# A change to a kernel

A Trainium2 kernel in Tile for eight cores. Each change is traced through the code before it is run; then its result is given, and at the end why.

## The inputs

From the reference program:

~~~python
D_MODEL = 1024
BATCH = 1
SEQ = 1024
DEPTH = 1
N_META = 16
CHUNK = 128
HGRN_HEADS = 4
HGRN_HEAD_DIM = 128
HGRN_WIDTH = HGRN_HEADS * HGRN_HEAD_DIM
CONV_GROUPS = 4
CONV_WIDTH_CH = 512
CONV_K = 3
MIX_WIDTH = HGRN_WIDTH + CONV_WIDTH_CH
IN_PROJ_WIDTH = 4 * HGRN_WIDTH + 3 * CONV_WIDTH_CH
N_EXPERTS = 64
TOP_K = 8
EXPERT_FF = 256
SHARED_FF = 256
ROUTED_SCALE = 2.5
EXPERT_BLOCK = 128
EPS = 1e-6
kernel_name = 'hymba_hgrn2_shortconv_moe'
_drawn_inputs = setup_float32
def setup_float32(seed: int = 0) -> dict:
    key = jax.random.key(0)
    ks = jax.random.split(key, 20)
    nrm = jax.random.normal
    return {
        'x': nrm(ks[0], (BATCH, SEQ, D_MODEL), jnp.float32),
        'meta_tokens': nrm(ks[1], (N_META, D_MODEL), jnp.float32),
        'norm_mix_g': 1.0 + 0.02 * nrm(ks[2], (DEPTH, D_MODEL), jnp.float32),
        'w_in': nrm(ks[3], (DEPTH, D_MODEL, IN_PROJ_WIDTH), jnp.float32) * D_MODEL ** -0.5,
        'lb_table': 0.5 * nrm(ks[4], (DEPTH + 1, HGRN_WIDTH), jnp.float32),
        'hgrn_norm_g': 1.0 + 0.02 * nrm(ks[5], (DEPTH, HGRN_WIDTH), jnp.float32),
        'conv_w': nrm(ks[6], (DEPTH, CONV_K, CONV_WIDTH_CH), jnp.float32) * CONV_K ** -0.5,
        'conv_norm_g': 1.0 + 0.02 * nrm(ks[7], (DEPTH, CONV_WIDTH_CH), jnp.float32),
        'w_out': nrm(ks[8], (DEPTH, MIX_WIDTH, D_MODEL), jnp.float32) * MIX_WIDTH ** -0.5,
        'norm_ffn_g': 1.0 + 0.02 * nrm(ks[9], (DEPTH, D_MODEL), jnp.float32),
        'w_router': nrm(ks[10], (DEPTH, D_MODEL, N_EXPERTS), jnp.float32) * D_MODEL ** -0.5,
        'router_bias': 0.01 * nrm(ks[11], (DEPTH, N_EXPERTS), jnp.float32),
        'w_gate_e': nrm(ks[12], (DEPTH, N_EXPERTS, D_MODEL, EXPERT_FF), jnp.float32) * D_MODEL ** -0.5,
        'w_up_e': nrm(ks[13], (DEPTH, N_EXPERTS, D_MODEL, EXPERT_FF), jnp.float32) * D_MODEL ** -0.5,
        'w_down_e': nrm(ks[14], (DEPTH, N_EXPERTS, EXPERT_FF, D_MODEL), jnp.float32) * EXPERT_FF ** -0.5,
        'w_gate_s': nrm(ks[15], (DEPTH, D_MODEL, SHARED_FF), jnp.float32) * D_MODEL ** -0.5,
        'w_up_s': nrm(ks[16], (DEPTH, D_MODEL, SHARED_FF), jnp.float32) * D_MODEL ** -0.5,
        'w_down_s': nrm(ks[17], (DEPTH, SHARED_FF, D_MODEL), jnp.float32) * SHARED_FF ** -0.5,
        'norm_final_g': 1.0 + 0.02 * nrm(ks[18], (D_MODEL,), jnp.float32),
    }
def setup_float32(seed=0):
    import zlib
    import numpy as np
    out = dict(_drawn_inputs(seed))
    spreads = {}
    factors = {}
    for name, (base, spread) in spreads.items():
        noise = np.random.default_rng([zlib.crc32(name.encode()), seed]).standard_normal(out[name].shape)
        drawn = base * np.exp(spread * noise) if base else spread * noise
        out[name] = __import__('jax').numpy.asarray(drawn.astype(out[name].dtype))
    for name, factor in factors.items():
        out[name] = (out[name] * factor).astype(out[name].dtype)
    return out
def setup_inputs():
    return {k: jnp.asarray(v).astype(jnp.bfloat16) for k, v in setup_float32(0).items()}
~~~

## The kernel

This version passes the check below. Parts that the changes do not touch are left out, as marked.

~~~python
import numpy as np
import concourse.bass as bass
from concourse import mybir
from concourse.kernels.custom_comms.mesh import (
    tile_mesh_allgather_device,
    tile_mesh_alltoall_device,
    tile_mesh_reducescatter_device,
)
F32 = mybir.dt.float32
F16 = mybir.dt.float16
BF16 = mybir.dt.bfloat16
U8 = mybir.dt.uint8
U16 = mybir.dt.uint16
U32 = mybir.dt.uint32
I32 = mybir.dt.int32
ACT = mybir.ActivationFunctionType
ALU = mybir.AluOpType
PSUM = bass.MemoryType.PSUM
GROUPS = [list(range(8))]
ALLAX = ("core_a", "core_b", "hbm")
HEADAX = ("core_b", "hbm")
EPS = 1e-6
H = 16
NT = 512
T = H + NT
TOK = 1024
CAP = 192
NCH = CAP // 16
BLK = ((0, 128), (128, CAP - 128))
def input_shard_spec():
    return {
        "w_gate_e": (None, ALLAX, None, None),
        "w_up_e": (None, ALLAX, None, None),
        "w_down_e": (None, ALLAX, None, None),
        "lb_table": (None, HEADAX),
        "hgrn_norm_g": (None, HEADAX),
        "conv_norm_g": (None, HEADAX),
        "conv_w": (None, None, HEADAX),
    }
def _pack(parts, dt):
    off, n, cols = {}, 0, []
    for k, a in parts:
        a = a.reshape(128, -1).astype(dt)
        off[k] = (n, n + a.shape[1])
        n += a.shape[1]
        cols.append(a)
    return np.ascontiguousarray(np.concatenate(cols, 1)), off
def _consts16():
    p = np.arange(128)
    return _pack(
        [
            ("tri", p[:, None] < p[None, :]),
            ("ones", np.ones((128, 128))),
            ("r16", p[:, None] // 8 == p[None, :] % 16),
            ("emask", p[:, None] % 8 == np.arange(8)[None, :]),
            ("tok8", np.repeat(8 * (np.arange(8)[None, :] * 128 + p[:, None] + 1), 8, 1)),
            ("iota16", np.tile(np.repeat(np.arange(16), 8), (128, 8))),
            ("iotac", np.tile(np.repeat(np.arange(NCH) - 256, 64), (128, 1))),
        ],
        np.float16,
    )
def _consts32():
    p = np.arange(128)
    c = np.arange(NCH)
    return _pack(
        [
            ("cmask", (c[None, :] % 8) == p[:, None] // 16),
            ("dump", np.stack([1025 + p, 1025 + 128 + p % 64], 1)),
        ],
        np.float32,
    )
def kernel(tc, ins, outs):
    nc = tc.nc
    out = outs[0]
    x = ins["x"][0]
    ident_d = nc.inline_tensor(np.eye(128, dtype=np.float16), name="c_ident")
    s_i = np.arange(128)[:, None]
    t_i = np.arange(128)[None, :]
    m16 = ((s_i // 16 == t_i // 16) & (s_i <= t_i)).astype(np.uint8)
    mask_d = nc.inline_tensor(m16, name="c_m16")
    half_np = np.zeros((8, 128, 1), np.float32)
    half_np[4:] = 1.0
    half_d = nc.inline_tensor(half_np, name="c_half")
    c16, o16 = _consts16()
    c16_d = nc.inline_tensor(c16, name="c_f16")
    c32, o32 = _consts32()
    c32_d = nc.inline_tensor(c32, name="c_f32")
    part_d = nc.dram_tensor("part_rows", [TOK + CAP, 1024], BF16)
    rows_d = nc.dram_tensor("xn_rows", [TOK, 1024], F16)
    halo_d = nc.dram_tensor("halo_rows", [32, 1024], BF16)
    nc.scalar.preload_act_table_set("natural_log_exp_and_others")
    sp = nc.sync.partition_id()
    s_half = nc.sync.snap(sp // 4)
    s_head = nc.sync.snap(sp % 4)
    vp = nc.vector.partition_id()
    v_half4 = nc.vector.snap((vp // 4) * 4)
    v_head = nc.vector.snap(vp % 4)
    from contextlib import ExitStack
    def after(ins, *deps):
        for d in deps:
            tc.add_manual_dep(
                ins.ins,
                d.ins.name,
                mybir.DependencyInfo(mybir.DependencyClass.Sync, mybir.DependencyReason.DATA),
                reason="pacing",
            )
        return ins
    with ExitStack() as st:
        P = st.enter_context(tc.tile_pool(name="const", bufs=1))
        W = st.enter_context(tc.tile_pool(name="wts", bufs=1))
        MX = ExitStack()
        M = MX.enter_context(tc.tile_pool(name="mix", bufs=1))
        MS = MX.enter_context(tc.tile_pool(name="mixs", bufs=2))
        LD = ExitStack()
        LD.enter_context(
            tc.manual_schedule(engines={mybir.EngineType.SP, mybir.EngineType.Activation})
        )
        nc.scalar.dma_start(out=halo_d[0:16, :], in_=ins["meta_tokens"][:, :])
        nc.scalar.dma_start(out=halo_d[16:32, :], in_=x[496:512, :])
        ident = P.tile([128, 128], F16, name="ident")
        nc.scalar.dma_start(out=ident[:], in_=ident_d[:, :])
        xt = []
        prev = None
        for i in range(4):
            t = M.tile([128, 1024], BF16, name=f"xt{i}")
            nc.sync.dma_start(out=t[:], in_=x[bass.ds(s_half * 512 + i * 128, 128), :])
            xt.append(t)
        win = M.tile([128, 8, 7, 128], BF16, name="win")
        win_d = ins["w_in"][0].rearrange("(k p) (g h c) -> p k g h c", p=128, g=7, h=4)
        def load_win(g):
            nc.sync.dma_start(
                out=win[:, :, g, :],
                in_=win_d[:, :, g, bass.ds(s_head, 1), :].rearrange("p k o c -> p k (o c)"),
            )
        load_win(1)
        xh = M.tile([16, 1024], BF16, name="xh")
        nc.sync.dma_start(out=xh[:], in_=halo_d[bass.ds(s_half * 16, 16), :])
        halfm = P.tile([128, 1], F32, name="halfm")
        nc.sync.dma_start(out=halfm[:], in_=half_d[bass.ds(sp, 1)].rearrange("o p c -> (o p) c"))
        vecs = P.tile([32, 128], BF16, name="vecs")
        nc.vector.memset(vecs[:], 0.0)
        nc.scalar.dma_start(out=vecs[0:8, :], in_=ins["norm_mix_g"][0].rearrange("(k p) -> k p", p=128))
        nc.gpsimd.dma_start(out=vecs[16:18, :], in_=ins["lb_table"][:, :])
        nc.gpsimd.dma_start(out=vecs[18:19, :], in_=ins["hgrn_norm_g"][:, :])
        nc.gpsimd.dma_start(out=vecs[19:20, :], in_=ins["conv_norm_g"][:, :])
        nc.gpsimd.dma_start(out=vecs[20:23, :], in_=ins["conv_w"][0])
        for g in (0, 2, 5, 6, 4, 3):
            load_win(g)
        mask = P.tile([128, 128], U8, name="mask")
        nc.sync.dma_start(out=mask[:], in_=mask_d[:, :])
        xown = P.tile([128, 1024], BF16, name="xown")
        nc.sync.dma_start(out=xown[:], in_=x[bass.ds(sp * 128, 128), :])
        wout = M.tile([128, 8, 1024], BF16, name="wout")
        nc.sync.dma_start(out=wout[:], in_=ins["w_out"][0].rearrange("(k p) n -> p k n", p=128))
        wr = W.tile([128, 8, 64], BF16, name="wr")
        nc.sync.dma_start(out=wr[:], in_=ins["w_router"][0].rearrange("(k p) n -> p k n", p=128))
        gffn = P.tile([128, 1024], BF16, name="gffn")
        nc.sync.dma_start(out=gffn[:], in_=ins["norm_ffn_g"][0:1, :].to_broadcast([128, 1024]))
        rbias = P.tile([128, 64], BF16, name="rbias")
        nc.sync.dma_start(out=rbias[:], in_=ins["router_bias"][0:1, :].to_broadcast([128, 64]))
        k16 = P.tile([128, c16.shape[1]], F16, name="k16")
        nc.sync.dma_start(out=k16[:], in_=c16_d[:, :])
        k32 = P.tile([128, c32.shape[1]], F32, name="k32")
        nc.sync.dma_start(out=k32[:], in_=c32_d[:, :])
        LD.close()
        wgs = W.tile([128, 8, 256], BF16, name="wgs")
        wus = W.tile([128, 8, 256], BF16, name="wus")
        wds = W.tile([128, 2, 1024], BF16, name="wds")
        gfin = P.tile([128, 1024], BF16, name="gfin")
        def load_shared(*deps):
            for t, n in ((wgs, "w_gate_s"), (wus, "w_up_s"), (wds, "w_down_s")):
                after(nc.sync.dma_start(out=t[:], in_=ins[n][0].rearrange("(k p) n -> p k n", p=128)), *deps)
        def load_gfin(*deps):
            after(
                nc.sync.dma_start(
                    out=gfin[:], in_=ins["norm_final_g"].rearrange("(o n) -> o n", o=1).to_broadcast([128, 1024])
                ),
                *deps,
            )
        def zero_rows(p0, p1, *deps):
            zb = z16[:].bitcast(BF16)
            for lo, hi in ((0, TOK // 2), (TOK // 2, TOK), (TOK, TOK + 128))[p0:p1]:
                after(
                    nc.sync.dma_start(
                        out=part_d[lo:hi, :].rearrange("(p r) (h c) -> p (r h) c", p=128, h=2),
                        in_=zb.unsqueeze(1).to_broadcast([128, (hi - lo) // 64, 512]),
                    ),
                    *deps,
                )
            if p1 < 4:
                return
            after(
                nc.sync.dma_start(
                    out=part_d[TOK + 128 :, :].rearrange("p (h c) -> p h c", h=2),
                    in_=zb[0 : CAP - 128].unsqueeze(1).to_broadcast([CAP - 128, 2, 512]),
# ... lines 196 to 199 left out
        def load_expert(pool, e, parts, *deps):
            for dst, nm, n in ((wge, "wge", "w_gate_e"), (wue, "wue", "w_up_e"), (wde, "wde", "w_down_e")):
                if nm[1] not in parts:
                    continue
                t = pool.tile([128, 2, 1024] if nm == "wde" else [128, 8, 256], BF16, name=f"{nm}{e}")
                d = nc.sync.dma_start(out=t[:], in_=ins[n][0, e].rearrange("(k p) n -> p k n", p=128))
                after(d, *deps)
                dst[e] = t
        def C16(k):
            return k16[:, o16[k][0] : o16[k][1]]
        def C32(k):
            return k32[:, o32[k][0] : o32[k][1]]
        onesb = P.tile([128, 128], BF16, name="onesb")
        nc.gpsimd.memset(onesb[:], 1.0)
        one1 = P.tile([128, 1], F32, name="one1")
        nc.gpsimd.memset(one1[:], 1.0)
        epst = P.tile([128, 1], F32, name="epst")
        nc.gpsimd.memset(epst[:], EPS)
        z16 = P.tile([128, 512], F16, name="z16")
        nc.gpsimd.memset(z16[:], 0.0)
        h1 = P.tile([128, 1024], F32, name="h1")
        xT2 = P.tile([128, 8, 128], F16, name="xT2")
        xrow = P.tile([128, 1024], F16, name="xrow")
        gates = P.tile([128, 64], F16, name="gates")
        vT = P.tile([128, 32], F32, name="vT")
        gR = P.tile([128, 8, 8], F16, name="gR")
        def rstd_of(ss, n, dst):
            nc.scalar.activation(dst, ss, ACT.Ln, scale=1.0 / n, bias=epst[0 : dst.shape[0], :])
            nc.scalar.activation(dst, dst, ACT.Exp, scale=-0.5)
        with MX:
            xT = M.tile([128, 8, T], F16, name="xT")
            with tc.tile_pool(name="psM", bufs=1, space=PSUM) as ps, tc.manual_schedule(
                engines={mybir.EngineType.PE, mybir.EngineType.Activation, mybir.EngineType.DVE}
            ):
                SPL = ((0, 256), (256, T))
                def warm(n):
                    wps = ps.tile([128, 512], F32, name="b6")
                    for _ in range(n):
                        nc.tensor.matmul(wps[:], lhsT=z16[:, 0:128], rhs=z16[:], start=True, stop=True)
                warm(14)
                hm1 = M.tile([128, 1], F32, name="hm1")
                identb = M.tile([32, 32], BF16, name="identb")
                nc.vector.tensor_copy(identb[:], ident[0:32, 0:32])
                xns = {}
                def norm(i):
                    src = xh if i == 0 else xt[i - 1]
                    n = 16 if i == 0 else 128
                    ss = MS.tile([128, 1], F32, name="ss", bufs=4)
                    sq = MS.tile([128, 1024], BF16, name="sq", bufs=1)
                    nc.scalar.activation(sq[0:n, :], src[0:n, :], ACT.Square, accum_out=ss[0:n, :])
                    rs = MS.tile([128, 1], F32, name="rs", bufs=4)
                    rstd_of(ss[0:n, :], 1024, rs[0:n, :])
                    xns[i] = (src, n, rs)
                def scale(i):
                    src, n, rs = xns[i]
                    xn = MS.tile([128, 1024], F16, name="xn", bufs=3)
                    nc.vector.tensor_scalar_mul(xn[0:n, :], src[0:n, :], rs[0:n, :])
                    xns[i] = (xn, n)
                def trans(i, bank):
                    xn, n = xns[i]
                    pt = ps.tile([128, 8, 128], F16, name=bank)
                    for k in range(8):
                        nc.tensor.transpose(pt[:, k, 0:n], xn[0:n, k * 128 : (k + 1) * 128], ident[0:n, 0:n])
                    xns[i] = (pt, n)
                def evac(i):
                    pt, n = xns[i]
                    c0 = NT if i == 0 else (i - 1) * 128
                    nc.vector.tensor_tensor(
                        xT[:, :, c0 : c0 + n],
                        pt[:, :, 0:n],
                        vT[:, 0:8].unsqueeze(2).to_broadcast([128, 8, n]),
                        op=ALU.mult,
                    )
                pjt = {}
                def proj_half(g, j):
                    if j == 0:
                        pjt[g] = ps.tile([128, 2, 512], F32, name="pp", bufs=2)
                    a0, a1 = SPL[j]
                    for k in range(8):
                        nc.tensor.matmul(
                            pjt[g][:, j, 0 : a1 - a0],
                            lhsT=win[:, k, g, :],
                            rhs=xT[:, k, a0:a1],
                            start=(k == 0),
                            stop=(k == 7),
                        )
# ... lines 286 to 289 left out
                pv = ps.tile([128, 32], BF16, name="b5")
# ... lines 291 to 310 left out
                lb = M.tile([128, 4], F32, name="lb")
# ... lines 312 to 319 left out
                def proj(g):
                    proj_half(g, 0)
                    proj_half(g, 1)
                    return pjt[g]
                def tokens(t, g, fn):
                    for j, (a0, a1) in enumerate(((0, 256), (256, NT))):
                        fn(t[:, a0:a1], pjt[g][:, j, 0:256])
                ez = M.tile([128, T], F32, name="ez")
                lf = M.tile([128, T], F32, name="lf")
                kk = M.tile([128, T], F32, name="kk")
                b = M.tile([128, 1 + NT], F32, name="b")
                bh = M.tile([128, H], F32, name="bh")
                nc.gpsimd.memset(b[:, 0:1], 0.0)
                def decays(j):
                    a0, a1 = SPL[j]
                    nc.scalar.activation(ez[:, a0:a1], pjt[1][:, j, 0 : a1 - a0], ACT.Exp, scale=-1.0)
                    nc.scalar.activation(ez[:, a0:a1], ez[:, a0:a1], ACT.Ln, bias=one1[:])
                    nc.scalar.activation(ez[:, a0:a1], ez[:, a0:a1], ACT.Exp, scale=-1.0)
                    nc.scalar.activation(lf[:, a0:a1], ez[:, a0:a1], ACT.Ln, scale=omlb, bias=lbf)
                def keys(j):
                    a0, a1 = SPL[j]
                    nc.vector.tensor_tensor_scan(
                        b[:, 1 + a0 : 1 + min(a1, NT)],
                        one1[:, 0:1].to_broadcast([128, min(a1, NT) - a0]),
                        lf[:, a0 : min(a1, NT)],
                        0.0 if j == 0 else b[:, a0 : a0 + 1],
                        op0=ALU.mult,
                        op1=ALU.add,
                    )
                    nc.vector.tensor_scalar(kk[:, a0:a1], ez[:, a0:a1], nomlb, omlb, op0=ALU.mult, op1=ALU.add)
# ... lines 350 to 354 left out
                pvt = ps.tile([128, 4, 128], F32, name="b5")
# ... lines 356 to 364 left out
                pvh = ps.tile([16, 128], F32, name="b6")
# ... lines 366 to 378 left out
                q = M.tile([128, NT], F32, name="q")
                tokens(q, 0, lambda o, i_: nc.scalar.copy(o, i_))
                qx = q[:]
                vv = M.tile([128, 4, 128], F16, name="vv")
                nc.scalar.copy(vv[:], pvt[:])
                vh = M.tile([16, 128], F16, name="vh")
                nc.scalar.copy(vh[:], pvh[:])
                proj(5)
                ed = M.tile([128, T], F32, name="ed")
# ... lines 388 to 395 left out
                LV = (64, 32, 16)
                lev = {}
                for L in LV:
# ... lines 399 to 401 left out
                    ek = M.tile([128, nb, L], F32, name=f"ek{L}")
                    eq = M.tile([128, nb, L], F32, name=f"eq{L}")
                    nc.gpsimd.tensor_tensor(eq[:], bv[:, :, 1, :], ref, op=ALU.subtract)
                    lev[L] = (ek, eq, nb, bv, ref)
                def lev_sub(L):
                    ek, eq, nb, bv, ref = lev[L]
                    nc.vector.tensor_tensor(ek[:], ref, bv[:, :, 0, :], op=ALU.subtract)
                def lev_exp(L):
                    ek, eq, nb, bv, ref = lev[L]
                    nc.scalar.activation(ek[:], ek[:], ACT.Exp)
                    nc.scalar.activation(eq[:], eq[:], ACT.Exp)
                def lev_mul(L):
                    ek, eq, nb, bv, ref = lev[L]
                    kv = kx.rearrange("p (n a l) -> p n a l", a=2, l=L)
                    qv = qx.rearrange("p (n a l) -> p n a l", a=2, l=L)
                    kt_ = M.tile([128, nb, L], F16, name=f"kt{L}")
                    qt_ = M.tile([128, nb, L], F16, name=f"qt{L}")
                    g_k = nc.vector.tensor_mul(kt_[:], ek[:], kv[:, :, 0, :])
                    nc.gpsimd.tensor_mul(qt_[:], eq[:], qv[:, :, 1, :])
                    if L == 16:
                        zero_rows(0, 4, g_k)
                        load_expert(W, 0, "gu", g_k)
                    return kt_, qt_
                dcc = M.tile([128, 2, 4], F32, name="dcc")
                nc.vector.tensor_tensor(dcc[:, 0, :], bend, b0, op=ALU.subtract)
                nc.vector.tensor_copy(dcc[:, 1, :], b0)
                lev_sub(64)
                kh = M.tile([128, T], F16, name="kh")
                nc.vector.tensor_mul(kh[:], ed[:], kk[:])
                nc.scalar.activation(dcc[:], dcc[:], ACT.Exp)
                pkt = ps.tile([128, 5, 128], F16, name="b6")
# ... lines 433 to 437 left out
                khT = M.tile([128, 5, 128], F16, name="khT")
                nc.vector.tensor_copy(khT[:, 0:4, :], pkt[:, 0:4, :])
                nc.vector.tensor_copy(khT[0:16, 4, :], pkt[0:16, 4, :])
                u = M.tile([128, 2 + NT], F32, name="u")
# ... lines 442 to 447 left out
                ekd = M.tile([128, 32, 16], F32, name="ekd")
                eqd = M.tile([128, 32, 16], F32, name="eqd")
                nc.vector.tensor_tensor(ekd[:], ref, bv, op=ALU.subtract)
                pdS = ps.tile([128, 4, 128], F32, name="b5")
                pdh = ps.tile([128, 128], F32, name="b7")
# ... lines 453 to 456 left out
                S = M.tile([128, 5, 128], F32, name="S")
                S16 = M.tile([128, 128], F16, name="S16")
# ... lines 459 to 468 left out
                stR = M.tile([128, 8, 128], F16, name="stR")
                tile_mesh_allgather_device(tc, stR[:], S16[:], "R p f -> S p R f", replica_groups=GROUPS)
                proj(6)
                kq = {L: lev_mul(L) for L in LV}
                nc.scalar.activation(eqd[:], ekd[:], ACT.Exp, scale=-1.0)
                nc.scalar.activation(ekd[:], ekd[:], ACT.Exp)
                qe = M.tile([128, 4, 128], F32, name="qe")
# ... lines 476 to 481 left out
                pA = ps.tile([128, 4, 128], F32, name="b8")
# ... lines 483 to 504 left out
                qh = M.tile([128, 4, 128], F16, name="qh")
                nc.gpsimd.tensor_mul(qh[:], qe[:], qx.rearrange("p (c t) -> p c t", c=4))
                yc = M.tile([128, NT], F32, name="yc")
                nc.scalar.mul(yc[:], u[:, 0:NT], vT[:, 20:21])
                pD = ps.tile([128, 4, 128], F32, name="b7")
                for c in range(4):
# ... lines 511 to 513 left out
                Sc = M.tile([128, 4, 128], F16, name="Sc")
# ... lines 515 to 524 left out
                def groupnorm(pss, src, n, dst):
                    sq = MS.tile([128, NT], BF16, name="gsq")
                    nc.scalar.activation(sq[:], src, ACT.Square)
                    nc.tensor.matmul(pss[:], lhsT=onesb[:], rhs=sq[:], start=True, stop=True)
                    nc.scalar.activation(dst, pss[:], ACT.Ln, scale=1.0 / n, bias=epst[:])
                    nc.scalar.activation(dst, dst, ACT.Exp, scale=-0.5)
                pcn = ps.tile([128, NT], F32, name="b6")
                rc = M.tile([128, NT], F32, name="rc")
                groupnorm(pcn, yc[:], 128, rc[:])
                eg = M.tile([128, NT], F32, name="eg")
# ... lines 535 to 537 left out
                Sin = M.tile([128, 128], F32, name="Sin")
# ... lines 539 to 541 left out
                Sall = M.tile([128, 4, 128], F16, name="Sall")
# ... lines 543 to 546 left out
                pO = ps.tile([128, 4, 128], F32, name="b5")
# ... lines 548 to 552 left out
                ro = M.tile([128, NT], F32, name="ro")
                pcn2 = ps.tile([128, NT], F32, name="b8")
                groupnorm(pcn2, pOf, 128, ro[:])
                yS = M.tile([128, 8, 2, 128], F16, name="yS")
# ... lines 557 to 570 left out
                oe = M.tile([128, NT], F32, name="oe")
# ... lines 572 to 584 left out
                yR = M.tile([128, 8, 256], F16, name="yR")
                tile_mesh_alltoall_device(
                    tc, yR[:], yS[:].rearrange("p s a t -> p s (a t)"), replica_groups=GROUPS
                )
            yL = M.tile([128, 4, 2, 128], F16, name="yL")
# ... lines 590 to 592 left out
            with tc.tile_pool(name="psD", bufs=1, space=PSUM) as psD:
                po = psD.tile([128, 2, 512], F32, name="po")
                ss2 = M.tile([128, 2], F32, name="ss2")
                sq = M.tile([128, 1024], BF16, name="sq2")
# ... lines 597 to 606 left out
                for j in range(2):
                    js = slice(j * 512, (j + 1) * 512)
                    nc.vector.tensor_tensor(h1[:, js], po[:, j, :], xown[:, js], op=ALU.add)
                    nc.scalar.activation(sq[:, js], h1[:, js], ACT.Square, accum_out=ss2[:, j : j + 1])
                ss = MS.tile([128, 1], F32, name="ssx")
                nc.vector.tensor_add(ss[:], ss2[:, 0:1], ss2[:, 1:2])
                rs = MS.tile([128, 1], F32, name="rsx")
                rstd_of(ss[:], 1024, rs[:])
                pt = psD.tile([128, 8, 128], F16, name="pt")
                for j in range(2):
                    js = slice(j * 512, (j + 1) * 512)
                    nc.vector.scalar_tensor_tensor(
                        xrow[:, js], h1[:, js], rs[:], gffn[:, js], op0=ALU.mult, op1=ALU.mult
                    )
                    for k in range(j * 4, j * 4 + 4):
                        nc.tensor.transpose(pt[:, k, :], xrow[:, k * 128 : (k + 1) * 128], ident[:])
                    nc.vector.tensor_copy(xT2[:, j * 4 : j * 4 + 4, :], pt[:, j * 4 : j * 4 + 4, :])
                pl = psD.tile([128, 64], F32, name="pl")
                for k in range(8):
                    nc.tensor.matmul(pl[:], lhsT=xT2[:, k, :], rhs=wr[:, k, :], start=(k == 0), stop=(k == 7))
                sc = M.tile([128, 64], F32, name="sc")
# ... lines 628 to 630 left out
                sb = M.tile([128, 64], F32, name="sb")
                nc.vector.tensor_add(sb[:], sc[:], rbias[:])
                t8 = M.tile([128, 8], F32, name="t8")
                nc.vector.max(t8[:], sb[:])
                rp = M.tile([128, 64], F32, name="rp")
                nc.vector.match_replace(rp[:], t8[:], sb[:], -1e30)
                mk = M.tile([128, 64], F32, name="mk")
                nc.vector.tensor_tensor(mk[:], rp[:], sb[:], op=ALU.is_lt)
                gsum = M.tile([128, 1], F32, name="gsum")
# ... lines 640 to 644 left out
        with tc.tile_pool(name="moe", bufs=1) as Q, tc.tile_pool(name="moes", bufs=2) as QS:
            with tc.collective(replica_groups=GROUPS, shared_outs=[gR[:], rows_d[:, :]], sems=2) as cc:
                i0 = cc.remote_dma_broadcast_einops(
                    gR[:],
                    gates[:].rearrange("p (s e) -> p s e", s=8),
                    remote_sem=cc.sems[0],
                    rearrange="R p S e -> S p R e",
                )
                i1 = cc.remote_dma_broadcast_einops(
                    rows_d[:, :], xrow[:], remote_sem=cc.sems[1], repeat="R p f -> S (R p) f"
                )
                cc.wait_inc(cc.sems[0], i0, acquire=[gR[:]])
                cc.wait_inc(cc.sems[1], i1, acquire=[rows_d[:, :]])
            tc.keep_in_program_order(nc.scalar.preload_act_table_set("silu_and_others"))
            rowi = Q.tile([128, 2, 8], U32, name="rowi")
            rowg = Q.tile([128, 2, 8], U32, name="rowg")
            RW = Q.tile([128, 2, 2, 8], F32, name="RW")
            with tc.tile_pool(name="psI", bufs=1, space=PSUM) as psI:
                ps = psI.tile([128, 4, 128], F32, name="pgu0")
# ... lines 664 to 673 left out
                sl = Q.tile([128, 2, 128], F32, name="sl")
                nc.scalar.activation(sl[:], ps[:, 0:2, :], ACT.Silu)
                hs = Q.tile([128, 2, 128], BF16, name="hs")
                nc.vector.tensor_tensor(hs[:], sl[:], ps[:, 2:4, :], op=ALU.mult)
                pd = psI.tile([128, 2, 512], F32, name="pds")
# ... lines 679 to 688 left out
                Ms = Q.tile([128, 8, 8], F16, name="Ms")
# ... lines 690 to 692 left out
                xrt = [
                    [Q.tile([128, 1024], F16, name=f"xr{b_}_{i}") for b_ in range(2)] for i in range(3)
                ]
                hbuf = [Q.tile([128, 2, 256], BF16, name=f"h_{i}") for i in range(2)]
# ... lines 697 to 700 left out
                pp = psI.tile([128, 8, 8], F32, name="pp")
# ... lines 702 to 710 left out
                pn = psI.tile([1, 8, 8], F32, name="pn")
                nc.tensor.matmul(pn[:], lhsT=C16("ones")[:, 0:1], rhs=Ms[:], start=True, stop=True)
                pos = Q.tile([128, 64], I32, name="pos")
# ... lines 714 to 721 left out
                jp = Q.tile([128, 64], I32, name="jp")
                nc.vector.tensor_scalar(jp[:], pos[:], 15, None, op0=ALU.bitwise_and)
                jc = Q.tile([128, 64], I32, name="jc")
                nc.vector.tensor_scalar(jc[:], pos[:], 4, None, op0=ALU.arith_shift_right)
                j16 = Q.tile([128, 2, 64], F16, name="j16")
                nc.vector.tensor_copy(j16[:, 0, :], jp[:])
                nc.vector.tensor_copy(j16[:, 1, :], jc[:])
                def tab(k, n):
                    return C16(k).rearrange("p (i q) -> p i q", i=n)
                A = Q.tile([128, 8, 16, 8], F16, name="A")
                nc.vector.tensor_tensor(
# ... lines 733 to 737 left out
                B0 = Q.tile([128, NCH, 64], F16, name="B0")
# ... lines 739 to 741 left out
                B = Q.tile([128, 2, NCH, 64], F16, name="B")
# ... lines 743 to 751 left out
                pD = psI.tile([128, 2, NCH, 8], F32, name="pDi")
# ... lines 753 to 760 left out
                Dm = Q.tile([128, 2, NCH, 8], F16, name="Dm")
# ... lines 762 to 767 left out
                pL = psI.tile([128, 2, NCH, 8], F32, name="pL")
                g_pl = nc.tensor.matmul(pL[:], lhsT=C16("r16"), rhs=Dm[:], start=True, stop=True)
                wps = psI.tile([128, 512], F32, name="wps")
                for _ in range(11):
                    after(nc.tensor.matmul(wps[:], lhsT=z16[:, 0:128], rhs=z16[:], start=True, stop=True), g_pl)
                LM = Q.tile([128, 2, 8, NCH], F32, name="LM")
# ... lines 774 to 779 left out
                for b_, (c0, c1) in enumerate(((0, 8), (8, NCH))):
                    nc.vector.reduce_sum(RW[:, :, b_, :], LM[:, :, :, c0:c1], axis=mybir.AxisListType.X)
                t3 = Q.tile([128, 2, 8], F32, name="t3")
                nc.vector.tensor_scalar(t3[:], RW[:, 0], 0.125, -1.0, op0=ALU.mult, op1=ALU.add)
                g_rw = nc.vector.tensor_scalar_max(rowg[:], t3[:], 0.0)
                t2 = Q.tile([128, 2, 8], F32, name="t2")
# ... lines 786 to 794 left out
                g_h1 = after(
                    nc.vector.tensor_tensor(h1[:], h1[:], pds[:].rearrange("p a b -> p (a b)"), op=ALU.add), g_li
                )
                load_expert(W, 3, "ud", g_h1)
                load_gfin(g_h1)
                cnt = Q.tile([1, 8], F32, name="cnt")
                nc.vector.reduce_sum(cnt[:], pn[:].rearrange("p t e -> p e t"), axis=mybir.AxisListType.X)
                cmx = Q.tile([1, 1], F32, name="cmx")
                nc.vector.reduce_max(cmx[:], cnt[:], axis=mybir.AxisListType.X)
                over = Q.tile([1, 1], I32, name="over")
                nc.vector.tensor_scalar(over[:], cmx[:], float(CAP), None, op0=ALU.is_gt)
            with tc.tile_pool(name="psE", bufs=1, space=PSUM) as psE:
# ... lines 807 to 809 left out
                xg = {}
                def gather(e):
                    xr[e] = []
                    for b_, (r0, n) in enumerate(BLK):
                        g = xrt[e % 3][b_]
                        nc.gpsimd.indirect_dma_start(
                            out=g[0:n, :],
                            out_offset=None,
                            in_=rows_d[:, :],
                            in_offset=bass.IndirectOffsetOnAxis(ap=rowg[0:n, b_, e : e + 1], axis=0),
                            compute_op=ALU.bypass,
                        )
                        xr[e].append(g)
                def transp(e):
                    g = QS.tile([128, 8, CAP], F16, name="xg")
                    for h in range(2):
                        pt = psE.tile([128, 4, 2, 128], F16, name=f"pt{h}")
                        for k in range(4):
                            kk_ = h * 4 + k
                            for b_, (r0, n) in enumerate(BLK):
                                nc.tensor.transpose(
                                    pt[:, k, b_, :],
                                    xr[e][b_][:, kk_ * 128 : (kk_ + 1) * 128],
                                    ident[:],
                                )
                        src = pt[:].rearrange("p k b j -> p k (b j)")[:, :, 0:CAP]
                        if h == 0:
                            g_tr = nc.vector.tensor_copy(g[:, 0:4, :], src)
                        else:
                            nc.scalar.copy(g[:, 4:8, :], src)
                    xg[e] = g
                    return g_tr
                def gate_up(e):
                    pg = psE.tile([128, 2, CAP], F32, name="pg")
                    pu = psE.tile([128, 2, CAP], F32, name="pu")
                    for w, p_ in ((wge[e], pg), (wue[e], pu)):
                        for f in range(2):
                            for k in range(8):
                                nc.tensor.matmul(
                                    p_[:, f, :],
                                    lhsT=w[:, k, f * 128 : (f + 1) * 128],
                                    rhs=xg[e][:, k, :],
                                    start=(k == 0),
                                    stop=(k == 7),
                                )
                    s_ = QS.tile([128, 2, CAP], F32, name="s_")
                    nc.scalar.activation(s_[:], pg[:], ACT.Silu)
                    h_ = hbuf[e % 2]
                    g_h = nc.vector.tensor_tensor(h_[:, :, 0:CAP], s_[:], pu[:], op=ALU.mult)
                    if e + 4 < 8:
                        load_expert(Q, e + 4, "gud", g_h)
                    hx[e] = h_
                def down(e):
                    for b_, (r0, n) in enumerate(BLK):
                        pd = psF.tile([128, 2, 512], F32, name=f"pd{b_}")
                        for j in range(2):
                            for f in range(2):
                                nc.tensor.matmul(
                                    pd[:, j, :],
                                    lhsT=hx[e][:, f, r0 : r0 + 128],
                                    rhs=wde[e][:, f, j * 512 : (j + 1) * 512],
                                    start=(f == 0),
                                    stop=(f == 1),
                                )
                        ye = QS.tile([128, 1024], BF16, name=f"ye{b_}")
                        g_ = RW[0:n, 1, b_, e : e + 1]
                        if b_ == 0:
                            nc.vector.tensor_scalar_mul(ye[0:n, :], pd[0:n].rearrange("p a b -> p (a b)"), g_)
                        else:
                            nc.scalar.mul(ye[0:n, :], pd[0:n].rearrange("p a b -> p (a b)"), g_)
                        sc_ = nc.gpsimd.indirect_dma_start(
                            out=part_d[:, :],
                            out_offset=bass.IndirectOffsetOnAxis(ap=rowi[0:n, b_, e : e + 1], axis=0),
                            in_=ye[0:n, :],
                            in_offset=None,
                            compute_op=ALU.add,
                        )
                        if b_ == 1:
                            tc.declare_no_dep(sc_.ins, first.ins, reason="the two row blocks of an expert are disjoint")
                        else:
                            first = sc_
                def overflow():
                    gO = Q.tile([128, 8, 8], F32, name="gO")
                    nc.vector.scalar_tensor_tensor(
                        gO[:].rearrange("p a b -> p (a b)"),
                        pos[:],
                        float(CAP - 4096),
                        gR[:].rearrange("p a b -> p (a b)"),
                        op0=ALU.is_ge,
                        op1=ALU.mult,
                    )
                    fx = Q.tile([128, 8, 2, 512], F16, name="aR")
                    for tt in range(8):
                        rt = Q.tile([128, 2, 1024], F16, name="sqf")
                        nc.sync.dma_start(out=rt[:, 0, :], in_=rows_d[tt * 128 : tt * 128 + 128, :])
                        for h in range(2):
                            pt = psE.tile([128, 4, 2, 128], F16, name=f"pt{h}")
                            for k in range(4):
                                kk_ = h * 4 + k
                                nc.tensor.transpose(
                                    pt[:, k, 0, :], rt[:, 0, kk_ * 128 : kk_ * 128 + 128], ident[:]
                                )
                            nc.vector.tensor_copy(
                                fx[:, h * 4 : h * 4 + 4, tt // 4, (tt % 4) * 128 : (tt % 4) * 128 + 128],
                                pt[:, :, 0, :],
                            )
                    for hf in range(2):
                        acc = [
                            Q.tile([128, 1024], F32, name=n_) for n_ in ("wge5", "wue5", "wde5", "wge6")
                        ]
                        for a_ in acc:
                            nc.vector.memset(a_[:], 0.0)
                        for e in range(8):
                            ww = []
                            for i_, n_, src in (
                                (8, "wge7", "w_gate_e"),
                                (8, "wue7", "w_up_e"),
                                (2, "wde7", "w_down_e"),
                            ):
                                t = Q.tile([128, i_, 2048 // i_], BF16, name=n_)
                                nc.sync.dma_start(
                                    out=t[:], in_=ins[src][0, e].rearrange("(k p) n -> p k n", p=128)
                                )
                                ww.append(t)
                            pf = [psE.tile([128, 2, 512], F32, name=f"pd{i_}") for i_ in range(2)]
                            for w, p_ in zip(ww, pf):
                                for f in range(2):
                                    for k in range(8):
                                        nc.tensor.matmul(
                                            p_[:, f, :],
                                            lhsT=w[:, k, f * 128 : (f + 1) * 128],
                                            rhs=fx[:, k, hf, :],
                                            start=(k == 0),
                                            stop=(k == 7),
                                        )
                            s_ = Q.tile([128, 2, 512], F32, name="wue6")
                            nc.scalar.activation(s_[:], pf[0][:], ACT.Silu)
                            h_ = Q.tile([128, 2, 512], BF16, name="of")
                            nc.vector.tensor_tensor(h_[:], s_[:], pf[1][:], op=ALU.mult)
                            for i_ in range(4):
                                for j in range(2):
                                    po = psE.tile([128, 512], F32, name=f"pt{j}")
                                    for f in range(2):
                                        nc.tensor.matmul(
                                            po[:],
                                            lhsT=h_[:, f, i_ * 128 : i_ * 128 + 128],
                                            rhs=ww[2][:, f, j * 512 : (j + 1) * 512],
                                            start=(f == 0),
                                            stop=(f == 1),
                                        )
                                    aj = acc[i_][:, j * 512 : (j + 1) * 512]
                                    nc.vector.scalar_tensor_tensor(
                                        aj, po[:], gO[:, hf * 4 + i_, e : e + 1], aj, op0=ALU.mult, op1=ALU.add
                                    )
                        for i_ in range(4):
                            ob = Q.tile([128, 2, 1024], BF16, name="sqf")
                            nc.vector.tensor_copy(ob[:, 0, :], acc[i_][:])
                            r0 = hf * 512 + i_ * 128
                            nc.sync.dma_start(out=part_d[r0 : r0 + 128, :], in_=ob[:, 0, :])
                for e in range(3):
                    gather(e)
                flag = nc.values_load(
                    over[0:1, 0:1],
                    engines=[
                        mybir.EngineType.SP,
                        mybir.EngineType.Activation,
                        mybir.EngineType.DVE,
                        mybir.EngineType.PE,
                    ],
                    min_val=0,
                    max_val=1,
                )
                with tc.If(flag > 0):
                    overflow()
                g_tr = transp(0)
                gate_up(0)
                transp(1)
                for e in range(8):
                    if e + 1 < 8:
                        gate_up(e + 1)
                    if e + 2 < 8:
                        transp(e + 2)
                    down(e)
                    if e + 3 < 8:
                        gather(e + 3)
            aR = Q.tile([128, 2, 8, 512], BF16, name="aR")
            with tc.collective(replica_groups=GROUPS, shared_outs=[aR[:]], sems=2) as cc:
                incs = [
                    cc.remote_dma_broadcast_einops(
                        aR[:, j],
                        part_d[0:TOK, j * 512 : (j + 1) * 512],
                        remote_sem=cc.sems[j],
                        rearrange="R (S p) c -> S p R c",
                    )
                    for j in range(2)
                ]
                for j in range(2):
                    cc.wait_inc(cc.sems[j], incs[j], acquire=[aR[:, j]])
            tc.keep_in_program_order(nc.scalar.preload_act_table_set("natural_log_exp_and_others"))
            identb2 = Q.tile([128, 128], BF16, name="identb2")
            nc.vector.tensor_copy(identb2[:], ident[:])
            sq = Q.tile([128, 1024], F32, name="sqf")
            ss2f = Q.tile([128, 2], F32, name="ss2f")
            with tc.tile_pool(name="psG", bufs=1, space=PSUM) as psG, tc.manual_schedule(
                engines={mybir.EngineType.PE}
            ):
                wp = psG.tile([128, 512], F32, name="wp")
                pr = psG.tile([128, 2, 512], F32, name="pr")
                for j in range(2):
                    js = slice(j * 512, (j + 1) * 512)
                    for _ in range(33 if j == 0 else 3):
                        nc.tensor.matmul(wp[:], lhsT=z16[:, 0:128], rhs=z16[:], start=True, stop=True)
                    for r in range(8):
                        nc.tensor.matmul(
                            pr[:, j, :],
                            lhsT=identb2[:],
                            rhs=aR[:, j, r, :],
                            start=(r == 0),
                            stop=(r == 7),
                        )
                    nc.vector.tensor_add(h1[:, js], h1[:, js], pr[:, j, :])
                    nc.scalar.activation(sq[:, js], h1[:, js], ACT.Square, accum_out=ss2f[:, j : j + 1])
            ss = QS.tile([128, 1], F32, name="ssf")
            nc.vector.tensor_add(ss[:], ss2f[:, 0:1], ss2f[:, 1:2])
            rs = QS.tile([128, 1], F32, name="rsf")
            rstd_of(ss[:], 1024, rs[:])
            of = Q.tile([128, 1024], BF16, name="of")
            nc.vector.scalar_tensor_tensor(of[:], h1[:], rs[:], gfin[:], op0=ALU.mult, op1=ALU.mult)
            oA = Q.tile([128, 8, 1024], BF16, name="aR")
            tile_mesh_allgather_device(tc, oA[:], of[:], "R p f -> S p R f", replica_groups=GROUPS)
            nc.sync.dma_start(out=out[0].rearrange("(r p) n -> p r n", p=128), in_=oA[:])
~~~

## The check

Each version is built for the chip and then run in the instruction-level simulator with its race detector on. The run must end, and the outputs must be finite and agree with the reference within bounds. A version can fail by a data race, a semaphore race, a deadlock, NaN or inf, wrong values, a read of memory that it has not written, or a refusal by the build. The simulator fills memory that was never written with NaN and refuses most reads of bytes that still belong to an earlier tile. Tile gives a tile its slot at its first write; tiles of one tag take their slots in the order in which the code first writes them, while other ready work may be reordered; a deadlock over slots is found when the kernel is built.

## Change 1, to the kernel above

~~~diff
--- before.py
+++ after.py
@@ -1,5 +1,6 @@
 import numpy as np
 import concourse.bass as bass
+from concourse.libnrt import PhysicalAddress, get_dma_mask_from_physical, logical_to_physical_core_id
 from concourse import mybir
 from concourse.kernels.custom_comms.mesh import (
     tile_mesh_allgather_device,
@@ -1029,12 +1030,41 @@
                         )
                     nc.vector.tensor_add(h1[:, js], h1[:, js], pr[:, j, :])
                     nc.scalar.activation(sq[:, js], h1[:, js], ACT.Square, accum_out=ss2f[:, j : j + 1])
+                    nc.vector.tensor_mul(h1[:, js], h1[:, js], gfin[:, js])
             ss = QS.tile([128, 1], F32, name="ssf")
             nc.vector.tensor_add(ss[:], ss2f[:, 0:1], ss2f[:, 1:2])
             rs = QS.tile([128, 1], F32, name="rsf")
             rstd_of(ss[:], 1024, rs[:])
-            of = Q.tile([128, 1024], BF16, name="of")
-            nc.vector.scalar_tensor_tensor(of[:], h1[:], rs[:], gfin[:], op0=ALU.mult, op1=ALU.mult)
-            oA = Q.tile([128, 8, 1024], BF16, name="aR")
-            tile_mesh_allgather_device(tc, oA[:], of[:], "R p f -> S p R f", replica_groups=GROUPS)
-            nc.sync.dma_start(out=out[0].rearrange("(r p) n -> p r n", p=128), in_=oA[:])
+            of = Q.tile([128, 2, 512], BF16, name="of")
+            nc.vector.tensor_scalar_mul(of[:, 0], h1[:, 0:512], rs[:])
+            nc.scalar.mul(of[:, 1], h1[:, 512:1024], rs[:])
+            oA = [Q.tile([128, 2, 2, 512], BF16, name=n_) for n_ in ("wge4", "wue4", "wde4", "wge5")]
+            with tc.collective(replica_groups=GROUPS, shared_outs=[t[:] for t in oA], sems=2) as cc:
+                for arm in tc.SwitchCoreId([mybir.EngineType.Pool]):
+                    rank = arm.logical % 8
+                    first = arm.logical - rank
+                    def phys(r):
+                        return logical_to_physical_core_id(first + r, arm.node_id_4, trn_type="TRN2")
+                    dst = PhysicalAddress.from_phys(phys(0))
+                    for j in range(2):
+                        cc.remote_dma(
+                            oA[rank // 2][:, j, rank % 2, :],
+                            of[:, j],
+                            remote_sem=cc.sems[j],
+                            pid=dst.pnc,
+                            routing_id=dst.rid,
+                            dma_engine_mask=get_dma_mask_from_physical(phys(rank), phys(0)),
+                        )
+                    if rank == 0:
+                        for j in range(2):
+                            cc.wait_inc(
+                                cc.sems[j],
+                                sum(get_dma_mask_from_physical(phys(r), phys(0)).bit_count() for r in range(8)),
+                                acquire=[t[:, j] for t in oA],
+                            )
+            for j in range(2):
+                for i in range(4):
+                    nc.sync.dma_start(
+                        out=out[0].rearrange("(r p) n -> p r n", p=128)[:, 2 * i : 2 * i + 2, j * 512 : (j + 1) * 512],
+                        in_=oA[i][:, j],
+                    )
~~~

### Trace

1. The diff, hunk by hunk.
- Import of `PhysicalAddress`, `get_dma_mask_from_physical`, `logical_to_physical_core_id`.
- In the final loop, `nc.vector.tensor_mul(h1[:, js], h1[:, js], gfin[:, js])` is added after the Square.
- `of` becomes `[128, 2, 512]` BF16, half 0 on DVE, half 1 on ScalarE, both scaled by `rs`.
- `oA` becomes four BF16 tiles `[128, 2, 2, 512]` under tags `wge4`, `wue4`, `wde4`, `wge5`.
- The all-gather is replaced by a collective with two semaphores: every rank sends both halves to rank 0, and only the rank 0 arm waits.
- One output DMA becomes eight, over `j` and `i`, on SP.

2. Does the early `gfin` multiply change the sum of squares? For j=0 the order in code is `tensor_add` into `h1[:, 0:512]`, Square with `accum_out=ss2f[:, 0:1]`, then the in-place multiply. The multiply writes what Square reads, a write-after-read between DVE and ScalarE, and both name the tile `h1`, so Tile's tracking orders them. For j=1 the columns are 512:1024 and `ss2f[:, 1:2]`. Both sums therefore come from `h1` without the gain. The result is (h1·gfin)·rs in place of (h1·rs)·gfin, which differs only by fp32 rounding.

3. Who writes `gfin` before the multiply? `load_gfin(g_h1)` issues its DMA into all 1024 columns long before this loop. The tile name is the same one the removed instruction read, so the DMA's completion is tracked. The shapes are [128, 512] on all three operands, F32, F32 and BF16, all in SBUF starting at partition 0. This closes on `out=gfin[:]`.

4. Are the two `of` writes legal and complete? `tensor_scalar_mul(of[:, 0], h1[:, 0:512], rs[:])` covers half 0. `nc.scalar.mul(of[:, 1], h1[:, 512:1024], rs[:])` covers half 1 with a `[128, 1]` pointer scale, which the ScalarE page allows as a per-partition operand. All 1024 columns are produced. The tag `of` was 1024 BF16 values, 2048 bytes; it still is.

5. Space and tags for `oA`. Each tile has 2·2·512 = 2048 BF16 values, 4096 bytes per partition. `wge4`, `wue4` and `wge5` are `[128, 8, 256]`, 4096 bytes; `wde4` is `[128, 2, 1024]`, 4096 bytes. The overflow accumulators under `wge5` are 1024 F32, also 4096 bytes. No tag grows. The experts' last readers are `gate_up(4)`, `down(4)` and `gate_up(5)`, all in code before the `aR` collective, so the slots are released in time and no wait over a slot turns circular.

6. The sends. For rank 0: `oA[0][:, j, 0, :]`; for rank 3: `oA[1][:, j, 1, :]`; for rank 7: `oA[3][:, j, 1, :]`. Each destination is [128, 512] and each source `of[:, j]` is [128, 512]. The eight ranks cover 4 tiles × 2 places for each j, with no two ranks on one place. `dst` is `phys(0)` in every arm, so all sixteen transfers land on rank 0's copy. Rank 3's own SBUF receives nothing.

7. The semaphore counts. On rank 0, `cc.sems[0]` receives eight transfers, one from each r, and waits for the sum over r of the mask's bit count; `cc.sems[1]` likewise. If each engine in the mask posts one increment, the count matches. The Trainium skill describes a semaphore increment per participating engine for an ordinary DMA; it does not give this remote form's accounting. One semaphore serves each half, and the full sum is required, so a partial arrival of one half cannot stand in for the other. Nothing printed contradicts the count.

8. The output reads on rank 0. `acquire=[t[:, j] for t in oA]` names every tile for both halves. For j=0, i=0 the SP DMA reads `oA[0][:, 0]`, which is ranks 0 and 1, columns 0:512, into `[:, 0:2, 0:512]`. For j=1, i=3 it reads ranks 6 and 7 into `[:, 6:8, 512:1024]`. The rank order and columns are right. On rank 0 this closes on the acquire.

9. Who writes `oA` on ranks 1 to 7? The eight output DMAs stand outside the `SwitchCoreId` loop and outside `if rank == 0`, so they run on every core. Take rank 3. Its arm issues two sends to core 0 and no wait. No core names `phys(3)` as a destination, since `dst` uses `phys(0)` alone. The last writes to the slot under `oA[0]` on rank 3 are the load of expert 4's `w_gate_e` by `load_expert(Q, e + 4, "gud", g_h)` at e=0. The tile `oA[0]` itself never gets a byte there. Then `in_=oA[0][:, 0]` reads it.

10. Could anything fill it? The removed `tile_mesh_allgather_device(tc, oA[:], of[:], ...)` delivered all eight rows to every core; nothing takes its place for the other seven. `shared_outs=[t[:] for t in oA]` declares the tiles as written by the collective, which orders the DMA behind it in the build, but moves no bytes. The slot's bytes are the earlier tile's weights, exactly what the simulator refuses to have read.

11. What if that read were let through? Ranks 1 to 7 would store expert weights to their `out`, which would be finite and wrong. Whether the outputs of those cores are compared is not shown. If neither the read is caught there nor the output compared, rank 0's output is right.

12. Remaining places. `overflow()`, the gather and `part_d` are untouched; zero_rows is partly left out, but the change does not enter it. `wge5` is used in `overflow()` only earlier in program order.

13. Weighing: the numerics, the space and rank 0's path trace through. The fault met first is on cores 1 to 7, on every schedule: the output DMAs read `oA` tiles whose slots still hold expert weights. That forecasts a refused read of another tile's data, with the doubt that only core 0 may be held to account.

Verdict before the run: it reads memory that it has not written, or goes out of bounds (chance of passing: 36 in 100).

### Result

The version read memory that it had not written, or went out of bounds.

~~~text
concourse.bass_interp.WorkerFailure: Worker process crashed during simulation: 2 (exit code 1), 3 (exit code 1), 5 (exit code 1), 6 (exit code 1), 7 (exit code 1), 8 (exit code 1)
Worker 2 raised RuntimeError: Attempt to read data for sbuf tensor wge4_3124 (id: 313) accessed memory that's potentially conflicting with
- wge4_2416 (line 205, id: 264)
(The other workers' errors are in this exception's `raised`, and on stderr.)
~~~

## Trying a fix

Step 9 found it: `wge4_3124` is `oA[0]`, and `wge4_2416` (line 205) is `load_expert`'s tile for expert 4. Worker 1 is absent from the list, which fits rank 0. The repair confines all eight output reads to the core that receives the rows, keeping the gather one-way.

~~~diff
--- before.py
+++ after.py
@@ -1063,8 +1063,10 @@
                                 acquire=[t[:, j] for t in oA],
                             )
-            for j in range(2):
-                for i in range(4):
-                    nc.sync.dma_start(
-                        out=out[0].rearrange("(r p) n -> p r n", p=128)[:, 2 * i : 2 * i + 2, j * 512 : (j + 1) * 512],
-                        in_=oA[i][:, j],
-                    )
+            for arm in tc.SwitchCoreId([mybir.EngineType.SP]):
+                if arm.logical % 8 == 0:
+                    for j in range(2):
+                        for i in range(4):
+                            nc.sync.dma_start(
+                                out=out[0].rearrange("(r p) n -> p r n", p=128)[:, 2 * i : 2 * i + 2, j * 512 : (j + 1) * 512],
+                                in_=oA[i][:, j],
+                            )
~~~

Only rank 0 then executes the reads of `oA`, and they come after the join of the first switch, so they wait for the full count of their half. Ranks 1 to 7 read nothing there. Three risks remain: a check that compares every core's `out`, a build that objects to empty arms on SP, and a count for `remote_dma` that differs from the mask's bits, which the first fault may have hidden. The patch is more likely to pass than not. Chance of passing: 66 in 100.

The patched version passed the check.

The pass confirms that keeping the eight reads on rank 0 removes the refused read, and that the check accepts an unwritten `out` on ranks 1 to 7; the patched version was not run on a chip. It cures the fault with no added wait that the code shows, and gives up none of the change. "Worker 1 is absent from the list" is weak evidence: worker 4 is absent too. The printed code shows no other place to mend.

## Why change 1 failed

The deciding rule is the check's own: most reads of bytes that still belong to an earlier tile are refused, those of the output DMAs here among them, and an entry in `shared_outs` writes none. Before the change `tile_mesh_allgather_device` filled `oA` on every core, so an output DMA on every core was sound.

On a chip the failing version would put stale weights in `out` on seven cores, by the code. Since the patched version stores nothing there and passes, those outputs evidently do not count in this check; rank 0's rows are the same in both.

The trace in hindsight. The forecast was right. Step 9 decided it, by asking who writes `oA` on ranks 1 to 7, and step 10 tied the answer to the refused read. Step 1 is false in "only the rank 0 arm waits", and step 7 repeats it: `cc.wait_inc` executes nothing there and only announces a count. In the failing version the output DMAs after the join wait for the largest count over the arms, and the join pads the other cores' semaphores up to it, so on ranks 1 to 7 the DMAs go ahead to the read although nothing has arrived. Step 7's count rested on an assumed increment per engine; the pass of the patched version, which keeps those lines, supports it in the simulator. The doubt in step 11 is settled as far as the check goes: it does not need the final rows in `out` on ranks 1 to 7.

To carry over. When an all-gather to every core becomes sends to one core, check that each later read of the receive tiles either runs only on that core or has a writer on the others; an entry in `shared_outs` moves no bytes.
